# A change to a kernel

A Trainium2 kernel in Tile. Each change is traced through the code before it is run; then its result is given, and at the end why.

## The inputs

From the reference program:

~~~python
D_MODEL = 1024
BATCH = 1
SEQ = 256
DEPTH = 2
DEEPNORM_ALPHA = (2 * DEPTH) ** 0.25
DEEPNORM_BETA = (8 * DEPTH) ** -0.25
LN_EPS = 1e-5
RMS_EPS = 1e-6
NUM_BUCKETS = 32
REL_MAX_DIST = 2048
REL_HEADS = 4
GDN_HEADS = 6
GDN_DK = 128
GDN_DV = 128
GDN_CONV = 4
GDN_CHUNK = 64
GDN_QK = GDN_HEADS * GDN_DK
GDN_V = GDN_HEADS * GDN_DV
SWA_CONFIGS = ((128, 1), (512, 4), (2048, 16))
SWA_GROUPS = len(SWA_CONFIGS)
SWA_HEADS = 4
SWA_HEAD_DIM = 64
SWA_BLOCK = 128
SWA_QKV = SWA_GROUPS * SWA_HEADS * SWA_HEAD_DIM
SWA_OUT = SWA_HEADS * SWA_HEAD_DIM
DIFF_HEADS = 4
DIFF_HEAD_DIM = 64
DIFF_QK = DIFF_HEADS * 2 * DIFF_HEAD_DIM
DIFF_V = DIFF_HEADS * 2 * DIFF_HEAD_DIM
Q_BLOCK = 128
GLA_HEADS = 4
GLA_DK = 64
GLA_DV = 128
GLA_GATE_RANK = 16
GLA_GATE_TAU = 16.0
GLA_CHUNK = 64
GLA_QK = GLA_HEADS * GLA_DK
GLA_V = GLA_HEADS * GLA_DV
D_FF = 2816
FFN_CONV = 3
EVEN_SIZES = (GDN_QK, GDN_QK, GDN_V, GDN_V, GDN_HEADS, GDN_HEADS, SWA_QKV, SWA_QKV, SWA_QKV)
N_MIXERS = 2
def setup_inputs(seed=0):
    out = dict(first_inputs(seed))
    for name, value in second_inputs(seed + 1).items():
        if name != "x":
            out[name + "_2"] = value
    return out
def setup_inputs(seed=0):
    import zlib
    import numpy as np
    out = dict(_drawn_inputs(seed))
    spreads = {}
    factors = {'gdn_norm_w': 3.852,
     'diff_lambda': 3.701,
     'diff_norm_w': 2.851,
     'gla_b_gate': 3.303,
     'gla_norm_w': 3.129,
     'ffn_conv_b': 2.767,
     'ret_gn_g_2': 8.0,
     'router_b_2': 4.097}
    for name, (base, spread) in spreads.items():
        noise = np.random.default_rng([zlib.crc32(name.encode()), seed]).standard_normal(out[name].shape)
        drawn = base * np.exp(spread * noise) if base else spread * noise
        out[name] = jnp.asarray(drawn.astype(out[name].dtype))
    for name, factor in factors.items():
        out[name] = (out[name] * factor).astype(out[name].dtype)
    return out
~~~

## The kernel

This version passes the check below. Parts that the changes do not touch are left out, as marked.

~~~python
import math
from contextlib import ExitStack, contextmanager
from itertools import zip_longest
import numpy as np
import concourse.bass as bass
import concourse.tile as tile
from concourse import mybir
F32 = mybir.dt.float32
F32R = mybir.dt.float32r
I32 = mybir.dt.int32
BF16 = mybir.dt.bfloat16
U8 = mybir.dt.uint8
AF = mybir.ActivationFunctionType
ALU = mybir.AluOpType
AX = mybir.AxisListType
PSUM = bass.MemoryType.PSUM
DRAM = bass.MemoryType.DRAM
P = 128
S = 256
NT = S // P
D = 1024
KD = D // P
D_FF = 2816
NFF = D_FF // P
LN_EPS = 1e-5
RMS_EPS = 1e-6
ALPHA = 4.0 ** 0.25
BIG = 1e30
GDN_H = 6
SWA_H = 4
# ... lines 31 to 36 stand in the diff
LAM_INIT = 0.8 - 0.6 * math.exp(-0.3 * 1)
def _consts():
    f = np.float32
    k = np.arange(P)[:, None]
    i = np.arange(P)[None, :]
    parts = {}
    parts["U"] = (k <= i)
    parts["U16"] = (k <= i) / 16.0
# ... lines 45 to 53 left out
    for g, m in enumerate((
# ... lines 55 to 62 left out
    parts["iota64"] = np.broadcast_to(np.arange(64, dtype=f)[None, :], (P, 64))
# ... lines 64 to 70 left out
    off, cols, pos = {}, [], 0
    for n, a in parts.items():
        a = np.asarray(a, f)
        off[n] = (pos, a.shape[1])
        pos += a.shape[1]
        cols.append(a)
# ... lines 77 to 90 left out
    return cf, off, np.ascontiguousarray(ci).view(np.int32), np.ascontiguousarray(oh)
CF, CFO, CI, OH = _consts()
class Chain:
    def __init__(self, gen, slot, ready=None, done=None):
        self.gen, self.slot, self.ready, self.done = gen, slot, ready, done
class Net:
    AHEAD_L = 5
    AHEAD_S = 2
    def __init__(self, ctx, tc, T, log=None):
        self.ctx, self.tc, self.nc, self.T = ctx, tc, tc.nc, T
        nc = self.nc
        e = ctx.enter_context
# ... lines 103 to 109 stand in the diff
        self.act = e(tc.tile_pool(name="act", bufs=1))
        self.sm = e(tc.tile_pool(name="sm", bufs=4))
        self.pmm = e(tc.tile_pool(name="pmm", bufs=3, space=PSUM))
        self.dram = e(tc.tile_pool(name="dram", bufs=1, space=DRAM))
        self.wq = self.wr = self.lnlast = None
        self.n = 0
        self.flip = 0
        self.defers = []
        self.flags = set()
        self.mhalf = self.const.tile([P, 8], F32, name="mhalf")
        nc.gpsimd.memset(self.mhalf, -0.5)
        self.ones = self.const.tile([P, P], F32, name="ones")
        nc.vector.memset(self.ones, 1.0)
        self.ident = self.const.tile([P, P], F32, name="ident")
        nc.gpsimd.memset(self.ident, 0.0)
        nc.gpsimd.affine_select(
            self.ident, self.ident, pattern=[[-1, P]], compare_op=ALU.not_equal,
            fill=1.0, base=0, channel_multiplier=1,
        )
    @contextmanager
    def segment(self, ny):
        with self.tc.tile_pool(name=self.nm("hl"), bufs=3) as self.hl, \
                self.tc.tile_pool(name=self.nm("yp"), bufs=ny) as self.yp, \
                self.tc.tile_pool(name=self.nm("lp"), bufs=1) as self.lp, ExitStack() as self.xps:
            self.xp = self.xps.enter_context(self.tc.tile_pool(name=self.nm("xp"), bufs=1))
            yield
            if self.rec:
                self.ends.append(len(self.splits))
    def nm(self, s):
        self.n += 1
        return f"{s}_{self.n}"
    def defer(self, fn, ticks=1):
        self.defers.append([ticks, fn])
    def tick(self):
        run = []
        for d in self.defers:
            d[0] -= 1
            if d[0] < 0:
                run.append(d)
# ... lines 149 to 151 left out
    def flush(self):
        while self.defers:
            self.tick()
    def drive(self, filler=None, chains=(), per=1):
        pend, active = list(chains), []
        alive = filler is not None
        def fill(n):
            nonlocal alive
            for _ in range(n):
# ... lines 161 to 168 left out
        while True:
            busy = {c.slot for c in active}
# ... lines 171 to 209 left out
    def bank(self):
        return self.pmm.tile([P, 512], F32, tag="mm", name=self.nm("ps"))
    def psum_phase(self, **tags):
        assert sum(tags.values()) <= 5
        self.pcn = tags
        return self.tc.tile_pool(name=self.nm("pph"), bufs=1, space=PSUM)
    def cb(self, tag):
        return self.pc.tile([P, 512], F32, tag=tag, bufs=self.pcn[tag], name=self.nm("pc"))
    def copy(self, out, in_):
        self.flip ^= 1
        if self.flip:
            self.nc.scalar.activation(out, in_, AF.Copy)
        else:
            self.nc.vector.tensor_copy(out, in_)
    def hilo(self, hi, lo, src):
        self.nc.scalar.activation(hi, src, AF.Copy)
        self.nc.vector.tensor_tensor(lo, src, hi.bitcast(F32), op=ALU.subtract)
    def rsqrt(self, out, v, n):
        self.nc.gpsimd.tensor_tensor(out, v, self.mhalf[:, :n], op=ALU.pow)
    def lnset(self, name="natural_log_exp_and_others"):
        self.tc.keep_in_program_order(self.nc.scalar.preload_act_table_set(name))
    @contextmanager
    def ordered(self, *engines):
# ... lines 233 to 235 left out
        last = {}
        for i in list(bb[n:]):
            if i.engine in engines:
                if i.engine in last:
                    self.tc.add_manual_dep(
                        i, last[i.engine],
                        mybir.DependencyInfo(mybir.DependencyClass.NoSync, mybir.DependencyReason.DATA),
                        reason="ordered")
                last[i.engine] = i.name
    def bcast_row(self, pool, src_row, n, tag):
        nc = self.nc
        t = pool.tile([P, n], F32, tag=tag, name=self.nm("bc"), bufs=1)
        r = self.lp.tile([P, D], F32, tag="row", bufs=1, name=self.nm("row"))
# ... lines 249 to 251 left out
    def cols(self, pool, src, n, m, tag):
        r = self.lp.tile([P, D], F32, tag="row", bufs=1, name=self.nm("cr"))[:, : m * P]
        r = r.rearrange("p (m c) -> p m c", m=m)
        for a, b, sr in src:
            self.nc.gpsimd.dma_start(r[:n, a:b, :], sr)
        return self.cols_of(pool, r, n, m, tag)
    def cols_of(self, pool, r, n, m, tag):
        ps = self.bank()
        o = pool.tile([P, m, n], F32, tag=tag, name=self.nm("cc"), bufs=1)
        for j in range(m):
            self.nc.tensor.transpose(ps[:, j * n : j * n + n], r[:n, j, :], self.ident[:n, :n])
        self.nc.vector.tensor_copy(o.rearrange("p m n -> p (m n)"), ps[:, : m * n])
        return o
    def bcast_dma(self, out, src, q):
        q.dma_start(out, bass.AP(tensor=src.tensor, offset=src.offset, ap=[[0, P], [1, out.shape[1]]]))
    def wload(self, src, shape, ring="w"):
# ... lines 268 to 274 stand in the diff
            self._loads_to(i + self.AHEAD_L)
# ... lines 276 to 283 stand in the diff
            t = pool.tile([P, 2048], F32, tag="w", name=self.nm("w"))
# ... lines 285 to 291 stand in the diff
        return self.ltile[i]
    def wsplit(self, i, cut=lambda v: v):
        j = self.si
        self.si += 1
        if self.rec:
            self.splits.append((i, cut))
        self._splits_to(j if self.rec else j + self.AHEAD_S, j)
        return self.stile.pop(j)
    def _splits_to(self, last, j):
        if not self.rec:
            last = min(last, next(e for e in self.ends if e > j) - 1)
        while self.snext <= last:
            i, cut = self.splits[self.snext]
            self._loads_to(i)
            v = cut(self.ltile[i])
            a, n = v.shape[1], int(np.prod(v.shape[1:]))
            h = self.hl.tile([P, 1024], F32R, tag="wh", name=self.nm("wh"))[:, :n]
            l = self.hl.tile([P, 1024], F32R, tag="wl", name=self.nm("wl"))[:, :n]
            if len(v.shape) == 4:
                s = lambda u: u.rearrange("p (a c b) -> p a c b", a=a, c=v.shape[2])
# ... lines 312 to 314 left out
            if len(v.shape) == 3:
                self.hilo(h, l, v)
            self.stile[self.snext] = (h, l)
# ... lines 318 to 324 left out
    def mm3(self, ps, lh, ll, rh, rl, first, last):
        mm = self.nc.tensor.matmul
        mm(ps, lh, rh, start=first, stop=False)
        mm(ps, lh, rl, start=False, stop=False)
        mm(ps, ll, rh, start=False, stop=last)
    def newxT(self):
        xh = self.xp.tile([P, KD, S], F32R, tag="xh", name=self.nm("xh"))
        xl = self.xp.tile([P, KD, S], F32R, tag="xl", name=self.nm("xl"))
        return xh, xl
    def build_xT(self, xn, cols=None, fill=None):
        nc = self.nc
        xh, xl = self.newxT()
        with self.tc.tile_pool(name=self.nm("bx"), bufs=2) as bp:
            for t in range(NT):
                if fill is not None:
                    self.drive(fill[t])
                for b in range(0, KD, 4):
                    ps = self.bank()
                    for j in range(4):
                        nc.tensor.transpose(ps[:, j * P : j * P + P],
                                            xn[:, t, (b + j) * P : (b + j + 1) * P], self.ident)
                    v = lambda u: u[:, b : b + 4, t * P : t * P + P]
                    lo = nc.vector
                    src = ps.rearrange("p (j c) -> p j c", j=4)
                    if cols is not None:
                        s_ = bp.tile([P, 4, P], F32, tag="bx", name=self.nm("bx"))
                        for j in range(4):
                            self.affine(s_[:, j, :], src[:, j, :], cols, b + j, j % 2)
                        src = s_
# ... lines 354 to 370 left out
        ps = self.bank()[:, :S]
        wh, wl = self.wsplit(piece, cut)
        ps = ps[: wh.shape[2]]
# ... lines 374 to 379 left out
    def projN(self, piece, c, x, post, first=False):
# ... lines 381 to 388 left out
        for k0, t in order:
# ... lines 390 to 414 left out
    def outproj(self, wd, ys, acc, n):
        last = []
# ... lines 417 to 442 left out
    def outproj_ln(self, wd, ys, x, gate=None):
        if gate is not None:
            self.xps.close()
            self.wqs = ExitStack()
            self.wq = self.wqs.enter_context(self.tc.tile_pool(
                name=self.nm("wq"), bufs=NQ, side=bass.opposite_side(self.tc.default_side)))
        with self.tc.tile_pool(name=self.nm("op"), bufs=1) as op, self.psum_phase(acc=4, x=1) as self.pc:
            if gate is not None:
                gate = self.ada_gate(op, gate)
            acc = self.newacc()
# ... lines 453 to 459 left out
        T, q = self.T, self.nc.gpsimd
# ... lines 461 to 467 left out
        ps = self.bank()
# ... lines 469 to 482 left out
    def ln_cols(self, s, i, j, ada=None):
        tt = self.nc.vector.tensor_tensor
# ... lines 485 to 487 left out
        sc, sh = self.adac[:, ada, 8:16], self.adac[:, ada, :8]
# ... lines 489 to 493 left out
    def ln_fix(self, rows, x, s, i, j, c=0, n=D):
        nc = self.nc
        x = x[:, :, c : c + n]
        for m, op in ((0, ALU.mult), (1, ALU.add)):
            src = self.T[("ln_g", "ln_b")[m] + ("", "_2")[s]][i, j : j + 1, c : c + n]
# ... lines 499 to 504 left out
    def ln_sums(self, tmp, x, acc, gate, paced, away):
        nc = self.nc
        V = nc.vector
# ... lines 508 to 522 left out
        def end(t):
# ... lines 524 to 551 left out
    def ln(self, tmp, x, acc, gate=None, end=None, paced=True):
# ... lines 553 to 560 left out
        if end is not None:
            (g, b), out = end
            V, G = nc.vector, nc.gpsimd
            for t, h in ((0, 1), (0, 0), (1, 0), (1, 1)):
                sl = slice(h * 512, h * 512 + 512)
# ... lines 566 to 591 left out
    def silu2(self, out, y, tmp):
        self.nc.scalar.activation(tmp, y, AF.Tanh, scale=0.5)
        self.nc.vector.scalar_tensor_tensor(out, tmp, 1.0, y, op0=ALU.add, op1=ALU.mult)
    def ffn(self, layer, xn, x):
        nc, T = self.nc, self.T
# ... lines 597 to 599 left out
        with self.tc.tile_pool(name=self.nm("ffn"), bufs=2) as fp, self.psum_phase(acc=4, x=1) as self.pc:
            acc = self.newacc()
# ... lines 602 to 604 left out
            cw = fp.tile([P, 4, n2], F32, name="ffcw", bufs=1)
            nc.vector.tensor_copy(cw[:, :, :NFF], ct[:, :, :NFF])
            nc.vector.tensor_scalar(cw[:, :, NFF:], ct[:, :, NFF:], 0.5, None, op0=ALU.mult)
            def unit(f, ws):
                o = (f % 2) * P
                ys = [fp.tile([P, S], F32, tag=f"ffy{s}", name=self.nm("ffy")) for s in range(2)]
# ... lines 611 to 623 left out
            def work():
                pend = []
                for f in range(NFF):
                    if f % 2 == 0:
                        ws = [self.wload(wup[:, :, s, f * P : f * P + 2 * P], [P, KD, 2 * P]) for s in range(2)]
                        wd = self.wload(wdn[:, f : f + 2, :], [P, 2, D])
# ... lines 630 to 639 left out
        nc, T = self.nc, self.T
        rel = self.rel = self.fst.tile([P, SWA_H, 256], F32, name="relT")
        tmp = pool.tile([P, 6, P], F32, tag="spT", name=self.nm("relA"), bufs=1).rearrange("p a b -> p (a b)")
        oh, line = tmp[:32, :384], tmp[:SWA_H, 384:]
# ... lines 644 to 652 left out
        ps = self.bank()
# ... lines 654 to 672 left out
        nc.vector.tensor_reduce(m, sc, axis=AX.X, op=ALU.max, negate=True)
# ... lines 674 to 685 left out
    def even_mixer(self, xn, n_ada=0):
        nc, T, tc = self.nc, self.T, self.tc
# ... lines 688 to 691 left out
        with tc.tile_pool(name="em", bufs=2) as gp, self.psum_phase(c0=2, c1=2, x=1) as self.pc:
# ... lines 693 to 847 left out
        nc, T = self.nc, self.T
# ... lines 849 to 858 left out
        ps = self.bank()
# ... lines 860 to 877 left out
        for _ in range(12):
            yield
        ps = self.bank()
# ... lines 881 to 899 left out
        tt, stt, ts = nc.vector.tensor_tensor, nc.vector.scalar_tensor_tensor, nc.vector.tensor_scalar
        mm = nc.tensor.matmul
        c = gs["c"]
        self.flags.add(("go", h))
        bank = lambda: self.cb(f"c{h % 2}")
        if h % 2 == 0:
            gs["on", h] = (gp.tile([P, NT, 2 * P], F32, tag="gon", name=self.nm("gon")),
                           self.sm.tile([P, NT, 2], F32, tag="goss", name=self.nm("goss")))
        on, ss = gs["on", h - h % 2]
# ... lines 909 to 969 left out
        ps = bank()
# ... lines 971 to 998 left out
        pd = bank()
# ... lines 1000 to 1008 left out
        pd = bank()
# ... lines 1010 to 1015 left out
        po = bank()
# ... lines 1017 to 1043 left out
    def odd_mixer(self, x, xn, n_ada=0):
        nc, T, tc = self.nc, self.T, self.tc
        win = T["w_in_odd"][0].rearrange("(k p) c -> p k c", p=P)
        fl = self.flags
        tt, stt = nc.vector.tensor_tensor, nc.vector.scalar_tensor_tensor
        mm = nc.tensor.matmul
        act = nc.scalar.activation
        with tc.tile_pool(name="om", bufs=2) as op, self.psum_phase(d0=1, d1=1, g=3) as self.pc:
# ... lines 1052 to 1295 left out
        for _ in range(min(n, len(self.adaq))):
# ... lines 1297 to 1327 left out
    def sb_attention(self, x, xn):
        nc, T, tc = self.nc, self.T, self.tc
        win = T["sb_w_in_2"][0].rearrange("(k p) c -> p k c", p=P)
        fl = self.flags
        mm, act = nc.tensor.matmul, nc.scalar.activation
        tt, stt = nc.vector.tensor_tensor, nc.vector.scalar_tensor_tensor
        ys = [None] * 8
        with tc.tile_pool(name="sb", bufs=2) as sp, self.psum_phase(z0=2, z1=2, o=1) as self.pc:
            one = lambda shape, nm: sp.tile(shape, F32, name=nm, bufs=1)
# ... lines 1337 to 1363 left out
            def pair(b):
                zs = [self.cb(f"z{b % 2}") for _ in range(2)]
                for kt in range(2):
                    for e in range(2):
                        sl = slice(e * 64, e * 64 + 64)
# ... lines 1369 to 1393 left out
                po = self.cb("o")
# ... lines 1395 to 1411 left out
    def rot_tables(self, pool):
        nc, T = self.nc, self.T
        ts, stt, act = nc.vector.tensor_scalar, nc.vector.scalar_tensor_tensor, nc.scalar.activation
# ... lines 1415 to 1419 left out
        src = T["positions_2"]
# ... lines 1421 to 1424 left out
        ts(ang, ang, fr, None, op0=ALU.mult)
# ... lines 1426 to 1434 left out
        for nmt, sh in (("rotc", 0.25), ("rots", 0.0)):
# ... lines 1436 to 1446 left out
    def retention(self, x, xn):
        nc, T, tc = self.nc, self.T, self.tc
        win = T["ret_w_in_2"][0].rearrange("(k p) c -> p k c", p=P)
        fl = self.flags
        mm, tt, ts = nc.tensor.matmul, nc.vector.tensor_tensor, nc.vector.tensor_scalar
        ys = [None] * 16
        with tc.tile_pool(name="rt", bufs=2) as rp, self.psum_phase(r=2, o=3) as self.pc:
# ... lines 1454 to 1492 left out
            def pair(hp):
                q, k, v = st[hp, 0], st[hp, 1], st["v", hp]
                pss = [self.cb("r") for _ in range(2)]
                for kt in range(2):
                    for a in range(2):
                        for e in range(2):
                            sl = slice(e * 64, e * 64 + 64)
# ... lines 1500 to 1510 left out
                for e in range(2):
                    po = self.cb("o")
# ... lines 1513 to 1527 left out
                for e in range(2):
                    while ("rg", hp, e) not in fl:
                        yield
                    for t in range(NT):
                        i = 2 * e + t
                        sl = slice(e * 256, e * 256 + 256)
# ... lines 1534 to 1555 left out
    def router(self, mp, hT):
        nc, T = self.nc, self.T
        tt, stt, ts = nc.vector.tensor_tensor, nc.vector.scalar_tensor_tensor, nc.vector.tensor_scalar
        red = nc.vector.tensor_reduce
        mm = nc.tensor.matmul
        E = N_EXP
        new = lambda n, *s: mp.tile([P, NT, *s], F32, tag="r_" + n, name=self.nm("r" + n), bufs=1)
        rw, rb, cst = self.moe_c
        ps = self.bank()
# ... lines 1565 to 1569 left out
        ps = self.bank()
# ... lines 1571 to 1575 left out
        l4, G = lg.rearrange("p t (g c) -> p (t g) c", c=4), NT * 4
        g4 = lambda v: v.rearrange("p (t g) -> p t g", t=NT)
        one = lambda v: v[:, :, None].to_broadcast([P, G, 4])
# ... lines 1579 to 1581 left out
        mx, pr, sm = new("mx", 1), new("pr", E + 8), new("sm", 1)
# ... lines 1583 to 1587 left out
        red(mx, g4(v1), axis=AX.X, op=ALU.max)
        tt(v2, v2, lx, op=ALU.max)
# ... lines 1590 to 1593 left out
        w2, w1 = tile("w2", G), tile("w1", G)
        tt(w2, v2, v1, op=ALU.subtract)
        nc.scalar.activation(w2, w2, AF.Exp)
        rk = cst["rk4"]
        def first(oh, v, m, r, n):
            b4 = lambda u: u[:, :, None].to_broadcast([P, n, 4])
            tt(oh, v, b4(m), op=ALU.is_ge)
            yield
            tt(oh, oh, rk[:, None, :].to_broadcast([P, n, 4]), op=ALU.mult)
            yield
            red(r, oh, axis=AX.X, op=ALU.max)
# ... lines 1605 to 1607 left out
        def groups():
            red(sm, pr[:, :, :E], axis=AX.X, op=ALU.add)
# ... lines 1610 to 1612 left out
            tt(pr[:, :, E:], pr[:, :, E:], bc(sm, 8), op=ALU.mult)
            yield
            tt(gs, pr[:, :, E : E + 4], pr[:, :, E + 4 :], op=ALU.add)
            yield
            red(gm, gs, axis=AX.X, op=ALU.max)
            yield
            yield from first(og, gs, gm, tile("gr", NT), NT)
        def members():
            yield from first(o1, l4, v1, tile("r1", G), G)
            stt(l4, o1, -BIG * 100.0, l4, op0=ALU.mult, op1=ALU.add)
            yield
            yield from first(o2, l4, v2, tile("r2", G), G)
            tt(sel, o1, o2, op=ALU.add)
            yield
        def weights():
            ts(w1, w2, 1.0, None, op0=ALU.add)
# ... lines 1629 to 1634 left out
        o1, o2, sel = tile("o1", G, 4), tile("o2", G, 4), tile("sel", G, 4)
        comb = new("comb", E)
        for _ in zip_longest(members(), groups(), weights()):
            pass
        ob = one(og.rearrange("p t g -> p (t g)"))
        s16 = lambda v: v.rearrange("p (t g) c -> p t (g c)", t=NT)
        c4 = comb.rearrange("p t (g c) -> p (t g) c", c=4)
        sb = tile("sb", NT, E, dt=BF16)
        tt(sb.rearrange("p t (g c) -> p (t g) c", c=4), sel, ob, op=ALU.mult)
        tt(sel, sel, ob, op=ALU.mult)
        tt(o1, o1, one(w1), op=ALU.mult)
        tt(o2, o2, one(w2), op=ALU.mult)
        tt(o1, o1, o2, op=ALU.add)
        tt(c4, o1, ob, op=ALU.mult)
        ps = self.bank()
        mm(ps[:, : 2 * E], cst["Lst16"], sb.rearrange("p t e -> p (t e)"), start=True, stop=False)
        mm(ps[:, E : 2 * E], cst["ones16"], sb[:, 0, :], start=False, stop=True)
        for t in range(NT):
            mm(ps[:, 2 * E : 3 * E], cst["ones16"], sb[:, t, :], start=t == 0, stop=t == 1)
# ... lines 1654 to 1669 stand in the diff
        nc.gpsimd.memset(rw, 0.0)
        nc.gpsimd.dma_start(rw[:, :, :N_EXP], T["router_w_2"].rearrange("(k p) e -> p k e", p=P))
        rb = pool.tile([P, N_EXP], F32, name="rbias")
        src = T["router_b_2"]
        nc.gpsimd.dma_start(rb, bass.AP(tensor=src.tensor, offset=src.offset, ap=[[0, P], [1, N_EXP]]))
        cst = self.cload(pool, "iota64", "rk16", "rk4", "sel16")
        cst.update(self.cload(pool, "Lst"))
        for n, v in (("Lst", cst["Lst"]), ("ones", self.ones)):
            cst[n + "16"] = pool.tile([P, P], BF16, name=n + "16")
            nc.gpsimd.tensor_copy(cst[n + "16"], v)
        self.moe_c = rw, rb, cst
    def moe(self, layer, xn, out=None):
        nc, T, tc = self.nc, self.T, self.tc
        tt, stt, ts = nc.vector.tensor_tensor, nc.vector.scalar_tensor_tensor, nc.vector.tensor_scalar
        mm = nc.tensor.matmul
        ia = 2 * layer + 1
# ... lines 1686 to 1713 stand in the diff
                for b in range(0, KD, 4):
                    ps = self.bank()
                    for j in range(4):
                        nc.tensor.transpose(ps[:, j * P : j * P + P], xn[:, t, (b + j) * P : (b + j + 1) * P],
# ... lines 1718 to 1739 stand in the diff
                            mm(ps[:, k * P : k * P + P], xn[:, t, (4 * a + k) * P : (4 * a + k + 1) * P],
                               pef[:, t, :], start=t == 0, stop=t == 1)
# ... lines 1742 to 1881 stand in the diff
    pass
def network(tc, T, log):
    with ExitStack() as ctx:
        net = Net(ctx, tc, T, log)
        nc = net.nc
        x = net.newx()
        net.lnset("exp_and_others")
        for t in range(NT):
            nc.sync.dma_start(x[:, t, :], T["x"][0][t * P : t * P + P, :])
        with net.segment(8), tc.tile_pool(name="fst", bufs=1) as net.fst:
            ada2 = lambda: [net.ada(n) for n in N_ADA[2:4]]
            for layer in range(2):
                if layer == 0:
                    ys = net.even_mixer(x, N_ADA[0])
                    net.outproj_ln(T["w_out_even"][0], ys, x)
                else:
                    ys = net.odd_mixer(xT, x, N_ADA[1])
                    net.outproj_ln(T["w_out_odd"][0], ys, x)
                xT = net.build_xT(x, net.ln_cols(0, layer, 0), ada2())
                net.ffn(layer, x, xT)
                if layer == 0:
                    xT = net.build_xT(x, net.ln_cols(0, layer, 1), ada2())
        mc = ctx.enter_context(tc.tile_pool(name="mc", bufs=1))
        net.moe_consts(mc)
        with net.segment(8):
            net.drive(net.ada(48))
            xT = net.build_xT(x, net.ln_cols(0, 1, 1, 0))
            ys = net.sb_attention(xT, x)
            net.outproj_ln(T["sb_w_out_2"][0], ys, x, 0)
        net.moe(0, x)
        with net.segment(16):
            xT = net.build_xT(x, net.ln_cols(1, 0, 1, 2))
            ys = net.retention(xT, x)
            net.outproj_ln(T["ret_w_out_2"][0], ys, x, 2)
        net.moe(1, x, T["out"][0].rearrange("(t p) d -> p t d", p=P))
        if net.rec:
            raise _Recorded((net.loads, net.splits, net.ends))
_CONSTS = {"cf": CF, "ci": CI, "oh": OH}
def kernel(**inputs):
# ... lines 1921 to 1923 left out
    def build(log):
        nc = bacc.Bacc("TRN2", target_bir_lowering=False, num_devices=1)
        T = {
            n: nc.dram_tensor(f"in_{n}_dram", a.shape, mybir.dt.from_np(a.dtype), kind="ExternalInput").ap()
            for n, a in arrays.items()
        }
        T["out"] = nc.dram_tensor("out_0_dram", (1, S, D), F32, kind="ExternalOutput").ap()
# ... lines 1931 to 1940 left out
~~~

## The check

Each version is built for the chip and then run in the instruction-level simulator with its race detector on. The run must end, and the outputs must be finite and agree with the reference within bounds. A version can fail by a data race, a semaphore race, a deadlock, NaN or inf, wrong values, a read of memory that it has not written, or a refusal by the build. The simulator fills memory that was never written with NaN and refuses most reads of bytes that still belong to an earlier tile. Tile gives a tile its slot at its first write; tiles of one tag take their slots in the order in which the code first writes them, while other ready work may be reordered; a deadlock over slots is found when the kernel is built.

## Change 1, to the kernel above

~~~diff
--- before.py
+++ after.py
@@ -31,6 +31,7 @@
 GRP = 3
 RET_H = 8
 N_EXP = 16
+NX = 7
 NW, NQ, NR = 6, 8, 4
 N_ADA = (18, 17, 3, 0)
 TP_MID, TP_LO = 0.0019350051879882812, 3.01991598195675e-07
@@ -103,7 +104,7 @@
         self.rec = log is None
         self.loads, self.splits, self.ends = ([], [], []) if log is None else log
         self.li = self.si = self.lnext = self.snext = 0
-        self.ltile, self.stile = {}, {}
+        self.ltile, self.stile, self.dyn = {}, {}, {}
         self.byname = {a.tensor.name: a.tensor for a in T.values()}
         self.const = e(tc.tile_pool(name="const", bufs=1))
         self.wp = e(tc.tile_pool(name="wp", bufs=NW))
@@ -268,7 +269,8 @@
         i = self.li
         self.li += 1
         if self.rec:
-            self.loads.append((src.tensor.name, src.offset, [list(a) for a in src.ap], shape, ring))
+            at = src if isinstance(src, tuple) else (src.tensor.name, src.offset, [list(a) for a in src.ap])
+            self.loads.append((at, shape, ring))
         if self.rec:
             self._loads_to(i)
         else:
@@ -276,8 +278,10 @@
         return i
     def _loads_to(self, i):
         while self.lnext <= min(i, len(self.loads) - 1):
-            name, off, ap, shape, ring = self.loads[self.lnext]
+            src, shape, ring = self.loads[self.lnext]
             if ring == "wq" and self.wq is None or ring == "wr" and self.wr is None:
+                break
+            if src[0] == "dynamic" and src not in self.dyn:
                 break
             n = int(np.prod(shape[1:]))
             pool = {"w": self.wp, "wq": self.wq, "wr": self.wr}[ring]
@@ -285,7 +289,11 @@
             v = t[:, :n]
             if len(shape) == 3:
                 v = v.rearrange("p (a b) -> p a b", a=shape[1])
-            self.nc.sync.dma_start(v, bass.AP(tensor=self.byname[name], offset=off, ap=ap))
+            if src[0] == "dynamic":
+                src = self.dyn[src]()
+            else:
+                src = bass.AP(tensor=self.byname[src[0]], offset=src[1], ap=src[2])
+            self.nc.sync.dma_start(v, src)
             self.ltile[self.lnext] = v
             self.lnext += 1
     def wtile(self, i):
@@ -1654,16 +1662,47 @@
         slot = new("slot", E)
         stt(slot, ps[:, : 2 * E].rearrange("p (t e) -> p t e", t=NT), 1000.0, s16(sel), op0=ALU.add, op1=ALU.mult)
         ts(slot, slot, -1000.0, None, op0=ALU.add)
-        cnt = mp.tile([P, 8], F32, name=self.nm("cnt"), bufs=1, tag="r_cnt")
-        ex8 = mp.tile([P, 3, 8], F32, name=self.nm("ex8"), bufs=1, tag="r_ex8")
-        exi = mp.tile([P, 8], I32, name=self.nm("exi"), bufs=1, tag="r_exi")
-        red(cnt, ps[:, 2 * E : 3 * E].rearrange("p (a b) -> p a b", b=2), axis=AX.X, op=ALU.max)
-        for r in range(3):
-            ts(ex8[:, r, :], cnt, 64.0 * (r + 1), None, op0=ALU.is_gt)
-        tt(ex8[:, 0, :], ex8[:, 0, :], ex8[:, 1, :], op=ALU.add)
-        tt(ex8[:, 0, :], ex8[:, 0, :], ex8[:, 2, :], op=ALU.add)
-        nc.vector.tensor_copy(exi, ex8[:, 0, :])
-        return slot, comb, exi
+        cnt = mp.tile([P, E], F32, name=self.nm("cnt"), bufs=1, tag="r_cnt")
+        nc.vector.tensor_copy(cnt, ps[:, 2 * E : 3 * E])
+        return slot, comb, cnt
+    def extra_units(self, mp, cnt):
+        nc = self.nc
+        E = N_EXP
+        G = nc.vector
+        tt, ts = G.tensor_tensor, G.tensor_scalar
+        io = self.moe_c[2]["iota64"]
+        tile = lambda n, *s, dt=F32: mp.tile([P, *s], dt, tag="u_" + n, name=self.nm("u" + n), bufs=1)
+        x, y, one = tile("x", E), tile("y", E), tile("one", E)
+        ts(x, cnt, 64.0, None, op0=ALU.is_gt)
+        for r in (2, 3):
+            ts(y, cnt, 64.0 * r, None, op0=ALU.is_gt)
+            tt(x, x, y, op=ALU.add)
+        c = [tile("c0", E), tile("c1", E)]
+        G.tensor_copy(c[0], x)
+        s = 1
+        while s < E:
+            G.tensor_copy(c[1][:, :s], c[0][:, :s])
+            tt(c[1][:, s:], c[0][:, s:], c[0][:, : E - s], op=ALU.add)
+            c.reverse()
+            s *= 2
+        c = c[0]
+        b = lambda v: v[:, None, :].to_broadcast([P, NX, E])
+        iu = io[:, :NX, None].to_broadcast([P, NX, E])
+        m, w = tile("m", NX, E), tile("w", NX, E)
+        tt(m, b(c), iu, op=ALU.is_gt)
+        tt(x, c, x, op=ALU.subtract)
+        tt(w, b(x), iu, op=ALU.is_le)
+        tt(m, m, w, op=ALU.mult)
+        off, ex, exi = tile("off", NX), tile("ex", NX + 1), tile("exi", NX + 1, dt=I32)
+        tt(w, m, b(x), op=ALU.mult)
+        nc.vector.tensor_reduce(off, w, axis=AX.X, op=ALU.add)
+        tt(off, off, io[:, :NX], op=ALU.subtract)
+        ts(off, off, 64.0, -64.0, op0=ALU.mult, op1=ALU.add)
+        tt(w, m, b(io[:, :E]), op=ALU.mult)
+        nc.vector.tensor_reduce(ex[:, :NX], w, axis=AX.X, op=ALU.add)
+        G.tensor_copy(ex[:, NX:], c[:, E - 1 :])
+        G.tensor_copy(exi, ex)
+        return m, off, exi
     def moe_consts(self, pool):
         T, nc = self.T, self.nc
         rw = pool.tile([P, KD, 32], F32, name="rw")
@@ -1686,28 +1725,36 @@
         scale, shift = self.adac[:, ia, 8:16], self.adac[:, ia, :8]
         cols = self.ln_cols(1, layer, 0, ia)
         cst = self.moe_c[2]
-        wg = T["moe_w_gate_2"][layer].rearrange("e (k p) f -> e p k f", p=P)
-        wu = T["moe_w_up_2"][layer].rearrange("e (k p) f -> e p k f", p=P)
-        wd = T["moe_w_down_2"][layer].rearrange("e (k p) d -> e p k d", p=P)
+        dram = [T[f"moe_w_{n}_2"][layer] for n in ("gate", "up", "down")]
+        wg, wu, wd = (w.rearrange("e (k p) f -> e p k f", p=P) for w in dram)
         NP = N_EXP // 2
         with self.wqs, tc.tile_pool(name=self.nm("wr"), bufs=NR) as self.wr, \
                 tc.tile_pool(name=self.nm("moe"), bufs=1) as mp, \
                 self.psum_phase(acc=4, x=1) as self.pc:
             pieces, nload, NB = {}, 0, NQ + NW + NR
+            def part(u, m, a):
+                d, n = dram[m], (512, 512, 256)[m]
+                v = d[bass.ds(unit_at(u), 1), a * n : a * n + n, :]
+                return v.rearrange("o (k p) f -> p (o k) f", p=P)
+            def ask(pr, m, e, a):
+                nonlocal nload
+                step, w = (4, 4, 2)[m], (wg, wu, wd)[m]
+                if pr < NP:
+                    src = w[2 * pr + e][:, a * step : a * step + step, :]
+                else:
+                    src = ("dynamic", layer, m, a)
+                    self.dyn[src] = lambda: part(0, m, a)
+                i = self.wload(src, [P, step, w.shape[3]],
+                               ring=("wq" if nload % NB < NQ else "w" if nload % NB < NQ + NW else "wr"))
+                pieces.setdefault((pr, m), []).append(i)
+                nload += 1
             order = [(0, 0)]
             for pr in range(NP):
                 order += [(pr, 1), *([(pr + 1, 0)] if pr < NP - 1 else []), (pr, 2)]
             for pr, m in order:
-                step, w = (4, 4, 2)[m], (wg, wu, wd)[m]
                 for a in range(2):
                     for e in range(2):
-                        i = self.wload(w[2 * pr + e][:, a * step : a * step + step, :], [P, step, w.shape[3]],
-                                       ring=("wq" if nload % NB < NQ else "w" if nload % NB < NQ + NW else "wr"))
-                        pieces.setdefault((pr, m), []).append(i)
-                        nload += 1
-            end = pieces[NP - 1, 2][-1]
-            self._loads_to(pieces[0, 0][0] + NB - 1)
-            follow = lambda pr, m: self._loads_to(min(pieces[pr, m][-1] + NB, end + NW - 1))
+                        ask(pr, m, e, a)
             big = lambda tag, shape, dt=F32, bufs=1: mp.tile(shape, dt, tag=tag, name=self.nm(tag), bufs=bufs)
             hT = big("y", [P, KD, S])
             for t in range(NT):
@@ -1718,22 +1765,25 @@
                                             self.ident)
                     for j in range(4):
                         self.affine(hT[:, b + j, t * P : t * P + P], ps[:, j * P : j * P + P], cols, b + j, j % 2)
-            slot, comb, exi = self.router(mp, hT)
+            slot, comb, cnt = self.router(mp, hT)
             io = cst["iota64"]
             acc = self.newacc()
-            vals = [nc.values_load(exi[:1, pr : pr + 1], min_val=0, max_val=3) for pr in range(NP)]
+            extra = {}
+            def unit_at(u):
+                if u not in extra:
+                    extra[u] = nc.values_load(extra["exi"][:1, u : u + 1], engines=[mybir.EngineType.SP],
+                                              min_val=0, max_val=N_EXP - 1)
+                return extra[u]
             fin = list(cols)
-            def gather(pr, xs=None, pt=None, cw=None, r=None):
-                so = slot[:, :, 2 * pr : 2 * pr + 2]
-                if r is not None:
-                    s0, so = so, big("so", [P, NT, 2])
-                    ts(so, s0, -64.0 * (r + 1), None, op0=ALU.add)
+            def gather(so, cb, bufs=2):
+                xs, pt = big("xs", [P, KD, P], bufs=bufs), big("pt", [P, S], F32R, bufs=3)
+                cw = big("cw", [P, 1], bufs=2)
                 pe = big("pe", [P, NT, 2, 64])
                 for t in range(NT):
                     tt(pe[:, t], io[:, None, :].to_broadcast([P, 2, 64]),
                        so[:, t, :, None].to_broadcast([P, 2, 64]), op=ALU.is_equal)
                 pef = pe.rearrange("p t e s -> p t (e s)")
-                for a in range(2 if xs is not None else 0):
+                for a in range(2):
                     ps = self.bank()
                     for k in range(4):
                         for t in range(NT):
@@ -1742,140 +1792,168 @@
                     for k in range(4):
                         self.affine(xs[:, 4 * a + k, :], ps[:, k * P : k * P + P],
                                     fin, 4 * a + k, k % 2)
-                if pt is None:
-                    return
                 ps = self.bank()
+                n = cb.shape[2]
                 for t in range(NT):
-                    mm(ps[:, 256:272], pef[:, t, :], comb[:, t, :], start=t == 0, stop=t == 1)
+                    mm(ps[:, 256 : 256 + n], pef[:, t, :], cb[:, t, :], start=t == 0, stop=t == 1)
                 for t in range(NT):
                     nc.tensor.transpose(ps[:, t * P : t * P + P], pef[:, t, :], self.ident)
                 for e in range(2):
                     sl = slice(64 * e, 64 * e + 64)
-                    ts(cw[sl], ps[sl, 256 + 2 * pr + e : 257 + 2 * pr + e], 0.5, None, op0=ALU.mult)
+                    ts(cw[sl], ps[sl, 256 + e : 257 + e], 0.5, None, op0=ALU.mult)
                 self.copy(pt, ps[:, :S])
-            def up(pr, m, xs, ps, k0=0, k1=KD):
-                wt = [self.wtile(i) for i in pieces[pr, m]]
-                for k in range(k0, k1):
-                    for e in range(2):
-                        mm(ps[64 * e : 64 * e + 64, :], xs[:, k, 64 * e : 64 * e + 64],
-                           wt[2 * (k // 4) + e][:, k % 4, :], start=k == 0, stop=k == KD - 1)
-                return ps
-            def flip(h, hT):
-                ps = self.bank()
-                for f in range(4):
-                    nc.tensor.transpose(ps[:, f * P : f * P + P], h[:, f * P : f * P + P], self.ident)
-                self.copy(hT, ps)
-            def down(pr, hT, hf, ps):
-                wt = [self.wtile(i) for i in pieces[pr, 2]]
-                for f in range(4):
-                    for e in range(2):
-                        mm(ps[64 * e : 64 * e + 64, :], hT[:, f * P + 64 * e : f * P + 64 * e + 64],
-                           wt[2 * (f // 2) + e][:, f % 2, hf * 512 : hf * 512 + 512], start=f == 0, stop=f == 3)
-                return ps
+                return xs, pt, cw
             def weigh(y, pd, cw):
                 nc.scalar.activation(y[:, 0, :], pd, AF.Copy, scale=cw)
                 stt(y[:, 1, :], pd, cw, y[:, 0, :].bitcast(F32), op0=ALU.mult, op1=ALU.subtract)
-            def scatter(pt, ys, hfs=(0, 1), first=False, last=False):
-                for t in range(NT):
-                    for hf, y in zip(hfs, ys):
-                        for v in range(2):
-                            i = mm(acc[t][hf], pt[:, t * P : t * P + P], y[:, v, :],
-                                   start=first and v == 0, stop=last and v == 1)
-                            tc.keep_in_program_order(i)
-            extra = {}
-            def extra_gate(pr, r=0):
-                if r == 0:
-                    extra[pr] = (big("ho", [P, 3, 512], bufs=2), big("po", [P, S], F32R, bufs=2),
-                                 big("cwo", [P, 1], bufs=2), big("xo", [P, KD, P]))
-                ho, po, cwo, xo = extra[pr]
-                with tc.If(vals[pr] > r):
-                    if r < 2:
-                        extra_gate(pr, r + 1)
-                    gather(pr, xo, *((po, cwo) if r == 0 else (None, None)), r=r)
-                    self.silu2(ho[:, r, :], up(pr, 0, xo, self.bank()), ho[:, r, :])
-                if r == 0:
-                    follow(pr, 0)
-            def extra_up(pr, r=0):
-                ho, _, _, xo = extra[pr]
-                with tc.If(vals[pr] > r):
-                    if r > 0:
-                        gather(pr, xo, r=r)
-                    tt(ho[:, r, :], ho[:, r, :], up(pr, 1, xo, self.bank()), op=ALU.mult)
-                    flip(ho[:, r, :], ho[:, r, :])
-                    if r < 2:
-                        extra_up(pr, r + 1)
-                if r == 0:
-                    follow(pr, 1)
-            def extra_down(pr, r=0):
-                ho, po, cwo, _ = extra[pr]
-                with tc.If(vals[pr] > r):
-                    if r > 0:
-                        gather(pr, pt=po, cw=cwo, r=r)
+            class Pair:
+                n = 512
+                def __init__(s, pr):
+                    s.pr = pr
+                def wt(s, m):
+                    return [self.wtile(i) for i in pieces[s.pr, m]]
+                def slots(s):
+                    so = slot[:, :, 2 * s.pr : 2 * s.pr + 2]
+                    return gather(so, comb[:, :, 2 * s.pr : 2 * s.pr + 2])
+                def up(s, m, xs, ps):
+                    wt = s.wt(m)
+                    for k in range(KD):
+                        for e in range(2):
+                            mm(ps[64 * e : 64 * e + 64, :], xs[:, k, 64 * e : 64 * e + 64],
+                               wt[2 * (k // 4) + e][:, k % 4, :], start=k == 0, stop=k == KD - 1)
+                    return ps
+                def down(s, hT, cw):
+                    wt = s.wt(2)
+                    y = big("y", [P, 2, 2, 512], F32R)
                     for hf in range(2):
-                        y = big("yx", [P, 2, 512], F32R)
-                        weigh(y, down(pr, ho[:, r, :], hf, self.bank()), cwo)
-                        scatter(po, [y], (hf,))
-                    if r < 2:
-                        extra_down(pr, r + 1)
-                if r == 0:
-                    follow(pr, 2)
-            def slots(pr):
-                xs, pt, cw = big("xs", [P, KD, P], bufs=2), big("pt", [P, S], F32R, bufs=3), big("cw", [P, 1], bufs=2)
-                gather(pr, xs, pt, cw)
-                return xs, pt, cw
-            def gate(pr, xs):
-                ps = up(pr, 0, xs, self.bank() if pr else self.cb("x"))
-                h = big("h", [P, 512])
+                        ps = self.cb("x") if hf == 0 else self.bank()
+                        for f in range(4):
+                            for e in range(2):
+                                mm(ps[64 * e : 64 * e + 64, :], hT[:, f * P + 64 * e : f * P + 64 * e + 64],
+                                   wt[2 * (f // 2) + e][:, f % 2, hf * 512 : hf * 512 + 512],
+                                   start=f == 0, stop=f == 3)
+                        weigh(y[:, hf], ps, cw)
+                    return y
+                def scatter(s, pt, y, first=False):
+                    for t in range(NT):
+                        for hf in range(2):
+                            for v in range(2):
+                                i = mm(acc[t][hf], pt[:, t * P : t * P + P], y[:, hf, v, :],
+                                       start=first and v == 0, stop=False)
+                                tc.keep_in_program_order(i)
+            class Unit(Pair):
+                n = 256
+                def __init__(s, u, wt=None):
+                    s.u = u
+                    s.wt = wt or (lambda m: [self.wtile(i) for i in pieces[NP, m]])
+                def slots(s):
+                    m, off = extra["m"], extra["off"]
+                    w = big("uw", [P, 2, NT, N_EXP])
+                    so, cb = big("uso", [P, NT, 2]), big("ucb", [P, NT, 2])
+                    b = m[:, s.u : s.u + 1, :].to_broadcast([P, NT, N_EXP])
+                    tt(w[:, 0], slot, b, op=ALU.mult)
+                    tt(w[:, 1], comb, b, op=ALU.mult)
+                    for i, o in enumerate((so, cb)):
+                        nc.vector.tensor_reduce(o[:, :, 0], w[:, i], axis=AX.X, op=ALU.add)
+                    ts(so[:, :, 0], so[:, :, 0], off[:, s.u : s.u + 1], None, op0=ALU.add)
+                    for o in (so, cb):
+                        nc.vector.tensor_copy(o[:, :, 1], o[:, :, 0])
+                    return gather(so, cb)
+                def up(s, m, xs, ps):
+                    wt = s.wt(m)
+                    for k in range(KD):
+                        for e in range(2):
+                            mm(ps[64 * e : 64 * e + 64, :256], xs[:, k, 64 * e : 64 * e + 64],
+                               wt[k // 4][:, k % 4, 256 * e : 256 * e + 256], start=k == 0, stop=k == KD - 1)
+                    return ps[:, :256]
+                def down(s, hT, cw):
+                    wt = s.wt(2)
+                    y = big("yu", [P, 2, 512], F32R)
+                    ps = self.cb("x")
+                    for f in range(4):
+                        for e in range(2):
+                            c = (f % 2) * P + 64 * (f // 2)
+                            mm(ps[64 * e : 64 * e + 64, :], hT[:, c : c + 64],
+                               wt[f // 2][:, f % 2, e * 512 : e * 512 + 512], start=f == 0, stop=f == 3)
+                    weigh(y, ps, cw)
+                    return y
+                def scatter(s, pt, y, last=False):
+                    for t in range(NT):
+                        for hf in range(2):
+                            sl = slice(64 * hf, 64 * hf + 64)
+                            for v in range(2):
+                                i = mm(acc[t][hf], pt[sl, t * P : t * P + P], y[sl, v, :],
+                                       start=False, stop=last and v == 1)
+                                tc.keep_in_program_order(i)
+            def gate(it, xs, ps):
+                ps = it.up(0, xs, ps)
+                h = big("h", [P, 512])[:, : it.n]
                 self.silu2(h, ps, h)
                 return h
-            xs, pt, cw = slots(0)
-            h = gate(0, xs)
-            extra_gate(0)
+            def flip(h):
+                n = h.shape[1]
+                ps = self.bank()
+                for f in range(n // P):
+                    nc.tensor.transpose(ps[:, f * P : f * P + P], h[:, f * P : f * P + P], self.ident)
+                hT = big("hT", [P, 512])[:, :n]
+                self.copy(hT, ps[:, :n])
+                return hT
+            def more(u):
+                with tc.If(extra["n"] > u):
+                    wt = {}
+                    for m in range(3):
+                        sh = [P, (4, 4, 2)[m], (512, 512, 1024)[m]]
+                        wt[m] = []
+                        for a in range(2):
+                            t = self.wr.tile([P, 2048], F32, tag="w", name=self.nm("wx"))
+                            v = t.rearrange("p (a b) -> p a b", a=sh[1])
+                            nc.sync.dma_start(v, part(u, m, a))
+                            wt[m].append(v)
+                    it = Unit(u, wt.get)
+                    xs, pt, cw = it.slots()
+                    h = gate(it, xs, self.bank())
+                    tt(h, h, it.up(1, xs, self.bank()), op=ALU.mult)
+                    it.scatter(pt, it.down(flip(h), cw))
+                    if u < NX - 1:
+                        more(u + 1)
+            its = [Pair(pr) for pr in range(NP)] + [Unit(0)]
+            cur = its[0].slots()
+            h = gate(its[0], cur[0], self.cb("x"))
             back = None
-            for pr in range(NP):
-                last = pr == NP - 1
-                ps = up(pr, 1, xs, self.cb("x") if pr else self.bank(), 0, 4)
-                if pr > 0:
-                    extra_down(pr - 1)
-                up(pr, 1, xs, ps, 4)
+            for n, it in enumerate(its):
+                last = n == NP
+                xs, pt, cw = cur
+                ps = it.up(1, xs, self.cb("x") if n else self.bank())
+                if n == NP - 2:
+                    extra["m"], extra["off"], extra["exi"] = self.extra_units(mp, cnt)
+                    for m in range(3):
+                        for a in range(2):
+                            ask(NP, m, 0, a)
                 tt(h, h, ps, op=ALU.mult)
                 if not last:
-                    nxt = slots(pr + 1)
-                if pr == 0:
+                    cur = its[n + 1].slots()
+                if n == 0:
                     for hf in range(2):
                         self.ln_fix(big("yx", [P, 2, 512]), xn, 1, layer, 0, hf * 512, 512)
                     fin[:] = scale, shift
-                if pr > 1:
-                    scatter(*back)
-                extra_up(pr)
-                hT = big("hT", [P, 512])
-                flip(h, hT)
+                if n > 0:
+                    back[0].scatter(*back[1:], **({"first": True} if n == 1 else {}))
+                hT = flip(h)
                 if not last:
-                    h = gate(pr + 1, nxt[0])
+                    h = gate(its[n + 1], cur[0], self.bank())
                 else:
                     tail, grow = (self.wq.tile([P, 2048], F32, tag="w", name=self.nm("tail")) for _ in range(2))
                     tail = tail.rearrange("p (t c) -> p t c", t=NT)
                     self.ada_gate_to(grow, ia)
-                y = big("y", [P, 2, 2, 512], F32R)
-                ys = y[:, 0], y[:, 1]
-                pd = down(pr, hT, 0, self.cb("x"))
-                weigh(ys[0], pd, cw)
-                if not last:
-                    extra_gate(pr + 1)
-                pd = down(pr, hT, 1, self.bank())
-                weigh(ys[1], pd, cw)
-                if pr == 0:
-                    scatter(pt, ys, first=True)
-                back = pt, ys
-                if not last:
-                    xs, pt, cw = nxt
+                back = it, pt, it.down(hT, cw)
             if out is not None:
-                gb = [big("xs", [P, D], bufs=2) for _ in range(2)]
+                gb = [big("gb", [P, D], bufs=2) for _ in range(2)]
                 for m in range(2):
                     nc.sync.dma_start(gb[m][:1], T[("ln_g_2", "ln_b_2")[m]][layer, 1:2, :])
                     nc.gpsimd.partition_broadcast(gb[m], gb[m][:1], channels=P)
-            extra_down(NP - 1)
-            scatter(*back, last=True)
+            extra["n"] = nc.values_load(extra["exi"][:1, NX : NX + 1], min_val=0, max_val=NX)
+            more(1)
+            back[0].scatter(*back[1:], last=True)
             self.ln(tail, xn, acc, grow[:, :D], None if out is None else (gb, out), paced=False)
         self.wq = self.wr = None
 class _Recorded(Exception):
~~~

### Trace

1. Hunks in order.
- `NX = 7` is a new constant.
- `self.dyn` is a new dict. `wload` may record a tuple source, and `_loads_to` breaks on a dynamic source not yet registered, otherwise it calls it.
- `router` returns `cnt` [P,16] in F32, copied from PSUM columns 32:48, instead of `exi`.
- `extra_units` is new: tags `u_x, u_y, u_one, u_c0, u_c1, u_m, u_w, u_off, u_ex, u_exi`, on the Vector engine.
- In `moe`: `part`, `ask`, `unit_at`; the prefetch call and `follow` are removed.
- `gather` now owns `xs` (2 bufs), `pt` (3) and `cw` (2).
- `Pair` and `Unit` classes. `Unit` uses tags `uw`, `uso`, `ucb`, `yu`.
- `more(u)` is a nest of `tc.If` with loads from `self.wr`.
- The main loop runs over nine items, and `gb` has its own tag. The last scatter comes after `more(1)`.

2. Is 7 enough units? There are 256 tokens with two experts each, so 512 assignments, and at most 256 per expert. An expert with x extra units needs 64x+1 tokens. Two with x=3 take 386, and one more with x=1 takes 65: 7 units in 451. Eight would need more than 512. The constant holds.

3. `extra_units` by hand. `x` counts the thresholds 64, 128, 192. The scan runs s=1,2,4,8 with `c.reverse()` each time, each pass writing the other tile, so no overlap in place. After four passes `c[0]` is the inclusive sum. Then `tt(x, c, x, subtract)` makes x the exclusive start. The mask is `c > u` and `start <= u`, one expert per unit. With x=2 at expert 3 and zeros elsewhere, start is 0 and c is 2; units 0 and 1 match. `off` = 64(start−u)−64, giving −64 and −128, the old `-64.0 * (r + 1)`. `exi` column 7 is the total. Shapes [P,7,16] reduce to [P,7]. `u_one` is never written or read, so it is harmless.

4. Is unit 0 safe when no expert overflows? The mask is zero, so slot sums to 0, plus −64 gives −64, which no iota value equals. The one-hot is zero, and the expert index is 0, a legal weight. Unselected tokens stand at −1000, further down after `off`. That is finite and adds nothing.

5. Unit arithmetic. Both halves of `so` are equal, so `xs` columns 0:64 and 64:128 hold the same tokens. `up` gives rows 64e the hidden columns 256e to 256e+255. `flip` makes two transposes; hidden block F sits at `(f % 2) * P + 64 * (f // 2)`. F=3 gives 192: block 1, half 1, correct. `down` reads `wt[f // 2][:, f % 2, ...]`, rows 128F of a [512,1024] weight, and half e gives output columns 512e. `part` yields [P,4,512] or [P,2,1024], equal to the tile views. Values agree.

6. Unit scatter uses K=64 slices `pt[sl]` and `y[sl]`, with the start partition at 0 or 64. The Trainium skill, in its PSUM page, warns of different row tiles writing one bank together. Here row tile 0 goes only to `acc[t][0]` and tile 64 only to `acc[t][1]`, while the pair's matmuls occupy all rows. No two distinct partial row tiles meet in one bank.

7. Accumulation flags: the first writer of `acc` is pair 0's scatter at n=1 with `{"first": True}`; `start` is only on v=0. Later ones use False, and the final one carries stop. Nothing opens the bank again.

8. Dynamic loads: `ask(NP, m, 0, a)` runs after `extra["exi"]` is assigned, and registers `self.dyn[src]` before `wload`. If look-ahead reaches these entries sooner, `src not in self.dyn` breaks. The key contains layer, so layer 1 does not find layer 0's function. `unit_at(0)` reads the register on SP, which issues the DMA. The body of `wtile` is left out; the printed lines show nothing wrong.

9. Do the rotating tags of the main loop fit? At iteration n, `cur = its[n + 1].slots()` holds `pt` n−1, n, n+1: three of three. `xs` holds n and n+1. `y` of pair n−1 is read by `back[0].scatter` before `it.down` of n writes `y` again, so one slot is enough. At n=8, pair 7's `y` is read, then unit 0's `down` writes `yu` instead. Fine up to here.

10. `more(1)` weights: six `wr` tiles over `NR` = 4 slots. Tiles 5 and 6 wait for the gate tiles; the gate matmuls depend only on tiles 1 and 2, so the PE can run them and free the slots. No cycle is found there. `pt` has three slots, with unit 0's held throughout; two remain for each nested unit, whose `pt` ends at its own scatter.

11. The same question for `yu`: who holds it across `more(1)`? It is made by `y = big("yu", [P, 2, 512], F32R)`, and `big` has `bufs=1`. At n=8, `back = it, pt, it.down(hT, cw)` writes yu number 1 in `weigh`. Its readers are the matmuls of `back[0].scatter(*back[1:], last=True)`, written after `more(1)`. Inside `more(1)`, `it.scatter(pt, it.down(flip(h), cw))` calls `big("yu", ...)` again: yu number 2, first written in `weigh` inside the If.

12. Can the scheduler dodge this by issuing unit 0's scatter early? It accumulates into `acc[t][hf]`, the same banks that the conditional unit's scatter writes earlier in program order, a write-after-write dependence. Every one of these matmuls also has `tc.keep_in_program_order(i)`. So the last scatter waits for the If's scatter, which waits for yu number 2, whose slot waits for the release of yu number 1, which waits for the last scatter. The cycle is closed. It does not depend on the runtime count, since the slot is assigned for the If body while the kernel is built. The old code avoided it by using `yx` for conditional results and `y` for the held one.

13. Remaining places: `gb` adds 8 KiB per partition, while `ho` (12 KiB), `po` and `xo` go away, so space shrinks. PSUM tags stay acc=4 and x=1; `cb("x")` is consumed before reuse. `ts` with `off[:, u]` as pointer scalar is F32. No operand is illegal on its engine.

14. Weighing: arithmetic, flags and loads close. The one-slot `yu`, held by unit 0 across `more(1)` and demanded inside it, is certain on every schedule and is met at build time before any simulation. The forecast is a slot deadlock found by the build.

Verdict before the run: it deadlocks (chance of passing: 4 in 100).

### Result

The version deadlocked.

~~~text
DeadlockException: Deadlock detected!
Tile pt_2237_12721 (needed by I-12687, BassTileConditionalBlock from kernel.py::1902) is waiting for a slot of tag 'pt' of pool 'moe_1942' (bufs=3); only 1 of that tag's slots is held (by pt_2205_12519), but this control-flow block can't start until as many are free as its body uses.
Tile w_2409_13744 (needed by I-13745, InstDMACopy from kernel.py::296) is waiting for a slot of tag 'w' of pool 'wp' (bufs=6); all of that tag's slots are held by w_2181_12381, w_2182_12383, w_2183_12385, w_2184_12387, w_2185_12389, w_2402_13657.
If the tiles on a line above must be live at the same time, raise bufs= for their tag or give some of them another tag.
  line 2016, in kernel: nc = build(log)
  line 2009, in build: with tile.TileContext(nc) as tc:
~~~

## Trying a fix

The conditional block at line 1902 cannot start: its body takes `pt` tiles, and nested `more` calls take up to six, more than `bufs=3`, so likely all three slots must be free. The named holder, `pt_2205_12519`, is unit 0's: its last reader is `back[0].scatter(*back[1:], last=True)`, written after `more(1)` and ordered behind the body's scatters. The change placed conditional units on the tag of the held one, where the old code used `po`. Line two follows from this: `w_2181` to `w_2185` are likely the next segment's look-ahead loads, `w_2402` and `w_2409` later ones; `w_2409` waits for a slot, and the readers of the six holders likely wait for this block to end. `yu` has the same slip. The body needs tags of its own for both; scattering unit 0 earlier would leave no unconditional matmul to carry the closing stop.

~~~diff
--- before.py
+++ after.py
@@ -1776,6 +1776,6 @@
                 return extra[u]
             fin = list(cols)
-            def gather(so, cb, bufs=2):
-                xs, pt = big("xs", [P, KD, P], bufs=bufs), big("pt", [P, S], F32R, bufs=3)
+            def gather(so, cb, tag="pt", bufs=3):
+                xs, pt = big("xs", [P, KD, P], bufs=2), big(tag, [P, S], F32R, bufs=bufs)
                 cw = big("cw", [P, 1], bufs=2)
                 pe = big("pe", [P, NT, 2, 64])
@@ -1846,4 +1846,5 @@
                 def __init__(s, u, wt=None):
                     s.u = u
+                    s.ptag, s.pbufs, s.ytag = ("po", 1, "yx") if wt else ("pt", 3, "yu")
                     s.wt = wt or (lambda m: [self.wtile(i) for i in pieces[NP, m]])
                 def slots(s):
@@ -1859,5 +1860,5 @@
                     for o in (so, cb):
                         nc.vector.tensor_copy(o[:, :, 1], o[:, :, 0])
-                    return gather(so, cb)
+                    return gather(so, cb, s.ptag, s.pbufs)
                 def up(s, m, xs, ps):
                     wt = s.wt(m)
@@ -1869,5 +1870,5 @@
                 def down(s, hT, cw):
                     wt = s.wt(2)
-                    y = big("yu", [P, 2, 512], F32R)
+                    y = big(s.ytag, [P, 2, 512], F32R)
                     ps = self.cb("x")
                     for f in range(4):
~~~

Conditional units now take `po` and `yx`, which nothing outside holds when the block starts; each nested unit finishes its scatter before the next opens, so one slot each suffices. `yx` already exists for `ln_fix` at n=0, so only `po` adds space, 1 KiB per partition, against about 18 KiB the change freed. The remaining risk is a hidden second fault: another shared tag, the six `wr` loads over four slots, or the dynamic loads, none of which the run reached. Passing is likelier than not. Chance of passing: 72 in 100.

The patched version passed the check.

The run confirms that separate tags close the deadlock; it tests neither the `yx` hunk alone nor the reading of `w_2181` to `w_2185`, which guesses at left-out lines, and nothing ran on a chip. The patch cures the fault for the check and keeps every part of the change. "would leave no unconditional matmul" is false: unit 0's scatter stays unconditional, but its stop would precede the block's. The "18 KiB" is gross: `gb` takes back 8 and `yu` 4.

## Why change 1 failed

By the message, a control-flow block starts only when as many slots of a tag are free as its whole body uses, so nested levels count together. A tile that the body does not use and whose readers stand behind the block must therefore keep off any tag whose slots the body needs in full. Before the change, conditional bodies wrote `po` and `yx`, while the held results lay in `pt` and `y`.

On a chip. The build stops while the instructions are being ordered, so no program exists and nothing reaches a chip.

The trace in hindsight. The forecast was right. Steps 11 and 12 decided it, by the right mechanism on another tag: a unit 0 tile held across `more(1)` for the last scatter. The message names `pt`, not `yu`.

Step 10 is false: "two remain for each nested unit" treats the levels one at a time, while the outermost block needs all three slots free at its start. The `yu` fault stands by the code, and the patched version lacks it, though no run tested it alone. Step 8 is false in saying that the body of `wtile` is left out: the printed body is `return self.ltile[i]`, which loads nothing. Its conclusion stands, because each `wload` calls `_loads_to` once the dynamic source is registered.

To carry over. When nested `tc.If` bodies allocate from a rotating tag, count the slots the whole outermost block uses, which are never more than `bufs` because its own tiles can take a slot in turn, and compare them with `bufs` minus the tiles that the block does not use and that are held for readers written after it. In the patched version six nested units share the one slot of `po`, which no tile outside holds.
